# A change to a kernel

A Trainium2 kernel in raw Bass. Each change is traced through the code before it is run; then its result is given, and at the end why.

## The inputs

From the reference program:

~~~python
D_MODEL = 1024
BATCH = 1
SEQ = 512
DEPTH = 2
DEC_BATCH = 1
DEC_SEQ = 512
PAST_LEN = 128
HEAD_DIM = 128
N_MEM = 256
MEM_HEADS = 4
MEM_WIDTH = MEM_HEADS * HEAD_DIM
DIL_GROUPS = ((128, 1), (512, 4), (2048, 16))
DIL_HEADS = 8
DIL_WIDTH = DIL_HEADS * HEAD_DIM
GLA_HEADS = 4
GLA_DK = D_MODEL // 2 // GLA_HEADS
GLA_DV = D_MODEL // GLA_HEADS
GLA_KW = GLA_HEADS * GLA_DK
GLA_VW = GLA_HEADS * GLA_DV
GLA_RANK = 16
GLA_TAU = 16.0
GLA_CHUNK = 64
BRANCH_A = DIL_WIDTH + MEM_WIDTH
BRANCH_B = GLA_VW + MEM_WIDTH
IN_A = 3 * len(DIL_GROUPS) * DIL_WIDTH + MEM_WIDTH + BRANCH_A
IN_B = 2 * GLA_KW + GLA_VW + 2 * GLA_RANK + MEM_WIDTH + BRANCH_B
N_A = (DEPTH + 1) // 2
N_B = DEPTH // 2
EPS = 1e-6
NEG = -1e30
kernel_name = 'hybrid_dilated_gla_memory_encoder'
F32 = jnp.float32
_drawn_inputs = setup_inputs
def setup_inputs(seed: int = 0) -> dict:
    key = jax.random.key(seed)
    ks = jax.random.split(key, 24)
    def w(k, shape, fan_in):
        return jax.random.normal(k, shape, F32) * (fan_in ** -0.5)
    def gain(k, shape):
        return 1.0 + 0.02 * jax.random.normal(k, shape, F32)
    return {
        'x_prompt': jax.random.normal(ks[0], (BATCH, SEQ, D_MODEL), F32),
        'x_sample': jax.random.normal(ks[1], (DEC_BATCH, DEC_SEQ, D_MODEL), F32),
        'mem_prompt': jax.random.normal(ks[2], (BATCH, N_MEM, D_MODEL), F32),
        'mem_sample': jax.random.normal(ks[3], (DEC_BATCH, N_MEM, D_MODEL), F32),
        'a_ln': gain(ks[4], (N_A, D_MODEL)),
        'a_win': w(ks[5], (N_A, D_MODEL, IN_A), D_MODEL),
        'a_mln': gain(ks[6], (N_A, D_MODEL)),
        'a_wmem': w(ks[7], (N_A, D_MODEL, 2 * MEM_WIDTH), D_MODEL),
        'a_wout': w(ks[8], (N_A, BRANCH_A, D_MODEL), BRANCH_A),
        'b_ln': gain(ks[9], (N_B, D_MODEL)),
        'b_win': w(ks[10], (N_B, D_MODEL, IN_B), D_MODEL),
        'b_wg_f': w(ks[11], (N_B, GLA_RANK, GLA_KW), GLA_RANK),
        'b_bg_f': 0.1 * jax.random.normal(ks[12], (N_B, GLA_KW), F32),
        'b_wg_b': w(ks[13], (N_B, GLA_RANK, GLA_KW), GLA_RANK),
        'b_bg_b': 0.1 * jax.random.normal(ks[14], (N_B, GLA_KW), F32),
        'b_onorm': gain(ks[15], (N_B, GLA_DV)),
        'b_mln': gain(ks[16], (N_B, D_MODEL)),
        'b_wmem': w(ks[17], (N_B, D_MODEL, 2 * MEM_WIDTH), D_MODEL),
        'b_wout': w(ks[18], (N_B, BRANCH_B, D_MODEL), BRANCH_B),
        'lnf': gain(ks[19], (D_MODEL,)),
    }
def setup_inputs(seed=0):
    import zlib
    import numpy as np
    out = dict(_drawn_inputs(seed))
    spreads = {}
    factors = {'a_ln': 8.0,
     'a_mln': 8.0,
     'b_ln': 3.149,
     'b_bg_f': 4.2,
     'b_bg_b': 11.96,
     'b_onorm': 55.752,
     'b_mln': 23.995,
     'lnf': 8.049}
    for name, (base, spread) in spreads.items():
        noise = np.random.default_rng([zlib.crc32(name.encode()), seed]).standard_normal(out[name].shape)
        drawn = base * np.exp(spread * noise) if base else spread * noise
        out[name] = __import__('jax').numpy.asarray(drawn.astype(out[name].dtype))
    for name, factor in factors.items():
        out[name] = (out[name] * factor).astype(out[name].dtype)
    return out
~~~

## The kernel

This version passes the check below. Parts that the changes do not touch are left out, as marked.

~~~python
from contextlib import ExitStack
import numpy as np
import concourse.bass as bass
from concourse import mybir
F32 = mybir.dt.float32
F32R = mybir.dt.float32r
U32 = mybir.dt.uint32
ALU = mybir.AluOpType
ACT = mybir.ActivationFunctionType
AX = mybir.AxisListType.X
P = 128
D = 1024
KC = D // P
SEQ = 512
NS = 2
TOK = NS * SEQ
NT = TOK // P
# ... lines 18 to 20 left out
DIL_HEADS = 8
DIL_W = DIL_HEADS * HD
NG = 3
MEM_HEADS = 4
MEM_W = MEM_HEADS * HD
RES = 4
QKV_A = 3 * NG * DIL_W
GATE_A = QKV_A + MEM_W
BRANCH = 1536
FC = BRANCH // P
GLA_HEADS = 4
# ... lines 32 to 34 left out
GQ, GK, GV = 0, GLA_HEADS * GDK, 2 * GLA_HEADS * GDK
GLR = GV + GLA_HEADS * GDV
# ... lines 37 to 45 left out
OPS_ALL = OPS * (PAIRS_HEAD * DIL_HEADS + MEM_HEADS)
RING = 5
MEM_C, GLA_C = 4, 6
C_MEM = [0]
C_OUT = [0]
C_LR = C_OUT[0] + KC
C_GLA = C_LR + 1
# ... lines 53 to 58 stand in the diff
def halves(j0, per, h, c):
    return (per // 2) * h + (j0 + c) // 2
def root_start(act, out, var, var_done, root, m):
    act.wait_ge(var_done, m + 1)
    act.activation(out, var, ACT.Ln).then_inc(root, 1)
    act.wait_ge(root, 2 * m + 1)
    act.activation(out, out, ACT.Exp, scale=-0.5).then_inc(root, 1)
def root_refine(dve, r, var, tmp, root, step, m):
    dve.wait_ge(root, 2 * m + 2)
    dve.tensor_tensor(tmp, r, r, ALU.mult).then_inc(step, 1)
    dve.wait_ge(step, 4 * m + 1)
    dve.tensor_tensor(tmp, tmp, var, ALU.mult).then_inc(step, 1)
    dve.wait_ge(step, 4 * m + 2)
    dve.tensor_scalar(tmp, tmp, -0.5, 1.5, ALU.mult, ALU.add).then_inc(step, 1)
    dve.wait_ge(step, 4 * m + 3)
    dve.tensor_tensor(r, r, tmp, ALU.mult).then_inc(step, 1)
def build(nc, A):
    with ExitStack() as top:
        def sb(name, shape, dt=F32, stack=top):
            return stack.enter_context(nc.sbuf_tensor(name, shape, dt))
        def sem(name):
            return top.enter_context(nc.semaphore(name))
# ... lines 81 to 83 left out
        xt_scratch = scratch("xt_scratch", (P, KC, TOK))
        mt_scratch = scratch("mt_scratch", (P, KC, MT))
        y_scratch = [scratch(f"y_scratch{i}", (FC, P, TOK)) for i in range(2)]
# ... lines 87 to 89 left out
        s_ps = ps("s_ps", 1024)
# ... lines 91 to 99 left out
        w_hi = [sb(f"w_hi{i}", [P, FC, P], F32R) for i in range(2)]
        w_lo = [sb(f"w_lo{i}", [P, FC, P], F32R) for i in range(2)]
        ring_in = [sem("ring_in0"), sem("ring_in1")]
        hi_done, lo_done = sem("hi_done"), sem("lo_done")
        z_ready = [sem("z_ready0"), sem("z_ready1")]
        z_free = [sem("z_free0"), sem("z_free1")]
        sum_done, var_done, root, step = (sem("norm_" + n) for n in ("sum_done", "var_done", "root", "step"))
        h_done, hh_done, hl_pool, hl_dve, diag_done, row_done = (
            sem("norm_" + n) for n in ("h_done", "hh_done", "hl_pool", "hl_dve", "diag_done", "row_done"))
        acc_whole = sem("acc_whole")
        x_stored, mt_stored = sem("x_stored"), sem("mt_stored")
        dil_stored = sem("dil_y_stored")
        wv_in = [sem("wv_in0"), sem("wv_in1")]
        wkv_in = [sem("wkv_in0"), sem("wkv_in1")]
# ... lines 114 to 119 left out
        ident_in, const_in, aux_in = sem("ident_in"), sem("const_in"), sem("aux_in")
        def w_view(w, col):
            return w.rearrange("(k p) c -> p k c", p=P)[:, :, bass.ds(col, P)]
        def w_load(sp, w, col, slot, j, nk=KC):
            columns = w_view(w, col)
            need(sp, lo_done, j - 1)
            sp.dma_start(w_raw[slot][:, 0:nk, :], columns).then_inc(ring_in[slot], 16)
        def split_hi(act, j, j_half, slot, nk=KC):
            act.wait_ge(ring_in[slot], 16 * j_half + 16)
            need(act, z_ready[1], j - 1)
            act.activation(w_hi[slot][:, 0:nk, :], w_raw[slot][:, 0:nk, :], ACT.Copy).then_inc(hi_done, 1)
        def split_lo(dve, j, slot, nk=KC):
            dve.wait_ge(hi_done, j + 1)
            dve.tensor_tensor(w_lo[slot][:, 0:nk, :], w_raw[slot][:, 0:nk, :],
                              w_hi[slot][:, 0:nk, :].bitcast(F32), ALU.subtract).then_inc(lo_done, 1)
        def unit(pe, j, slot, s, hi, lo, width=SEQ, nk=KC, arrival=None):
            if s == 0:
                pe.wait_ge(lo_done, j + 1)
            need(pe, z_free[s], j)
            tok = slice(s * width, (s + 1) * width)
# ... lines 140 to 155 left out
        raw = {"A11": w_raw[0][:, 0:4, :], "A12": w_raw[0][:, 4:8, :], "A21": w_raw[1][:, 0:4, :],
               "A22": w_raw[1][:, 4:8, :], "X": w_raw[0][:, 8:12, :], "Y": w_raw[1][:, 8:12, :]}
        op_raw = [raw[n] for n in ("A11", "X", "A22", "A21", "A11", "A12", "Y")]
        strassen_sems = [nc.alloc_semaphore("dil_" + n) for n in (
            "a22_in", "a21_in", "a11_in", "a12_in", "y22_in", "s_sum", "hi_op", "lo_op", "prod", "z_act", "z_dve")]
        raw_in = strassen_sems[:5]
        s_sum, hi_op, lo_op, prod, z_act, z_dve = strassen_sems[5:]
# ... lines 163 to 168 left out
        def pair_load(sp, w, cols, j):
            def quarter(c, d):
                return w.rearrange("(k p) c -> p k c", p=P)[:, 4 * d:4 * d + 4, bass.ds(cols[c], P)]
            for n, (name, c, d) in enumerate((("A22", 1, 1), ("A21", 1, 0), ("A11", 0, 0), ("A12", 0, 1), ("Y", 1, 1))):
                part = quarter(c, d)
                need(sp, lo_op, OPS * j - 4 + max(n, 1))
                sp.dma_start(raw[name], part).then_inc(raw_in[n], 16)
        def weight_sum(pool, j, n):
            if n == 1:
# ... lines 178 to 180 left out
                pool.tensor_tensor(raw["X"], raw["A21"], raw["A22"], ALU.add).then_inc(s_sum, 1)
            if n == 2:
                pool.wait_ge(raw_in[2], 16 * j + 16)
                pool.wait_ge(s_sum, 4 * j + 1)
                pool.tensor_tensor(raw["A22"], raw["X"], raw["A11"], ALU.subtract).then_inc(s_sum, 1)
            if n == 3:
                pool.wait_ge(lo_op, OPS * j + 1)
                pool.wait_ge(s_sum, 4 * j + 2)
                pool.tensor_tensor(raw["A11"], raw["A11"], raw["A21"], ALU.subtract).then_inc(s_sum, 1)
            if n == 4:
                pool.wait_ge(raw_in[3], 16 * j + 16)
                pool.wait_ge(s_sum, 4 * j + 3)
                pool.tensor_tensor(raw["A21"], raw["A12"], raw["A22"], ALU.subtract).then_inc(s_sum, 1)
        def op_split_hi(act, j, i, u):
# ... lines 195 to 199 left out
            act.activation(op_ring(w_hi, u), op_raw[i], ACT.Copy).then_inc(hi_op, 1)
        def op_split_lo(eng, j, i, u):
            eng.wait_ge(hi_op, OPS * j + i + 1)
            eng.tensor_tensor(op_ring(w_lo, u), op_raw[i], op_ring(w_hi, u).bitcast(F32), ALU.subtract).then_inc(lo_op, 1)
# ... lines 204 to 233 left out
        eps_set = sem("eps_set")
        def norm_split(tag, xT, acc, gain, hi, lo, first_chunk, st):
# ... lines 236 to 258 left out
            def _(act):
                root_start(act, rstd[:], var[:], var_done, root, M0)
                split_hi(act, first_chunk, first_chunk // 2, first_chunk % 2)
                for n in range(N):
                    k, s = n // NS, n % NS
                    act.wait_ge(h_done, n + 1)
                    act.activation(hi[:, k, toks[s]], h[n % NB][:], ACT.Copy).then_inc(hh_done, 1)
# ... lines 266 to 268 left out
            def _(pe):
# ... lines 270 to 278 left out
                pe.wait_ge(lo_done, first_chunk + 1)
                for s in range(NS):
                    need(pe, z_free[s], first_chunk)
                slot = first_chunk % 2
# ... lines 283 to 291 left out
            def _(dve):
# ... lines 293 to 298 left out
                dve.wait_ge(step, 4 * (M0 + 1))
# ... lines 300 to 320 left out
        def prologue(xa, qkv, h_hi, h_lo, early, st):
# ... lines 322 to 474 left out
            def _(act):
# ... lines 476 to 482 left out
                def high(o):
                    for b in range(2):
                        operand_ready(act, o, b)
                        if o in (3, 4):
                            act.wait_ge(turned, N)
                        if o in (5, 6):
                            act.wait_ge(kv_done, MEM_HEADS)
                        act.activation(h_hi[:, o, 2 * b:2 * b + 2, :], place[o][:, 2 * b:2 * b + 2, :], ACT.Copy).then_inc(hh_done, 1)
                def out(n, src, dst):
                    if n >= 2:
                        act.wait_ge(kv_out[n % 2], 16 * (n // 2))
                    act.activation(out_row[n % 2], src, ACT.Copy).then_inc(kv_moved, 1)
# ... lines 495 to 539 left out
            def _(dve):
# ... lines 541 to 545 left out
                def refine(g):
                    c = GROUPS[g]
                    root_refine(dve, rstd[:, c], var[:, c], tmp[:, c], root, step, g)
                    dve.wait_ge(step, 4 * g + 4)
# ... lines 550 to 566 left out
                def sums_of(o):
                    for b in range(2):
# ... lines 569 to 584 left out
                        dve.tensor_tensor(*args, ALU.subtract).then_inc(sums_done, 1)
# ... lines 586 to 659 left out
        def evict_act(act, qkv, j, p, i, natural, func=ACT.Copy):
            c, s, bank = {0: (0, 0, CHAIN[p]), 1: (1, 1, CROSS), 2: (0, 1, CHAIN[p]), 6: (1, 0, CHAIN[p])}[i]
            act.wait_ge(prod, OPS * j + i + 1)
            for o, b in outs(qkv, p, c, s, bank, natural):
                part = act.activation(o, b, func)
            part.then_inc(z_act, 1)
        def evict_dve(dve, qkv, j, p, i, natural):
# ... lines 667 to 669 left out
            for o, b in outs(qkv, p, c, s, bank, natural):
                part = dve.tensor_tensor(o, o, b, ALU.add)
            part.then_inc(z_dve, 1)
        def dilated(qkv, work, h_hi, h_lo, y_stored, ended):
            with ExitStack() as st:
# ... lines 675 to 683 left out
                down, part = (sb(n, [P, 2, RES], stack=st) for n in ("down", "part"))
# ... lines 685 to 688 left out
                (bias_in, bias_ready, qk_done, max_done, neg_done, exp_done, p_ready, tr_done, pt_ready,
                 vtr_done, v_ready, pv_done, gate_done, y_done, stat_out, stat_in, down_done, weight_done, join_step,
                 fac_done, fac_out, fac_in, mem_in) = dil_sems = [nc.alloc_semaphore("dil_" + n) for n in (
# ... lines 692 to 710 left out
                def _(sp):
                    def store(h):
                        sp.wait_ge(y_done, NS * h + NS)
                        sp.dma_start(y_scratch[0][h], y[:]).then_inc(y_stored, 16)
# ... lines 715 to 725 left out
                    for m in range(MEM_HEADS - 1):
                        pair_load(sp, w, cols(None, m + 1), PAIRS_HEAD * H8 + m + 1)
                        if m == 0:
                            store(H8 - 1)
                            for part, there in zip(memory_views(work), (mt_scratch, k_scratch, m_row_scratch)):
                                sp.dma_start(part, there).then_inc(mem_in, 16)
# ... lines 732 to 735 left out
                def _(pool):
                    nc.clear_and_free_semaphores(ended)
                    def stats_out(h, s):
                        pool.wait_ge(exp_done, NT * h + TPS * (1 - s) + TPS)
# ... lines 740 to 863 left out
                def _(act):
                    def exps(h, n):
# ... lines 866 to 869 left out
                        act.activation(x[s][:, TPS + t, :], x[s][:, TPS + t, :], ACT.Exp, bias=both[s][:, 1, t, 0:1],
                                       accum_out=both[s][:, 1, t, 1:2]).then_inc(exp_done, 1)
# ... lines 872 to 874 left out
                    def move_probs(h, n):
# ... lines 876 to 885 left out
                        act.activation(out, turned, ACT.Copy).then_inc(pt_ready, 1)
# ... lines 887 to 936 left out
                def _(dve):
# ... lines 938 to 956 left out
                    def join(h, s):
# ... lines 958 to 962 left out
                        dve.tensor_tensor(down[:], top_[:].rearrange("p (o r) -> p o r", o=1).to_broadcast([P, 2, RES]), neg,
                                          ALU.subtract).then_inc(down_done, 1)
                        dve.wait_ge(weight_done, n + 1)
                        dve.tensor_tensor(part[:], down[:], total, ALU.mult).then_inc(join_step, 1)
                        dve.wait_ge(join_step, 4 * n + 2)
                        dve.tensor_tensor(inv[:], part[:, 0, :], part[:, 1, :], ALU.add).then_inc(join_step, 1)
# ... lines 969 to 991 left out
                    def finish(h, s):
# ... lines 993 to 996 left out
                        tok = slice(s * SEQ, (s + 1) * SEQ)
                        dve.tensor_tensor(y[:, tok], o_ps[:], gate[:, tok], ALU.mult).then_inc(y_done, 1)
# ... lines 999 to 1009 left out
                    def memory_row(k):
                        dve.wait_ge(mem_in, 16 * 3)
                        m_g, _, m_row = memory_views(work)
                        dve.scalar_tensor_tensor(out=m_g[:, k, :], in0=m_g[:, k, :], scalar=gains[:, 1, k:k + 1], in1=m_row,
                                                 op0=ALU.mult, op1=ALU.mult)
                    def head(h, before, start, slots):
                        gating = slots < SLOTS_HEAD
                        for u in range(start, slots):
                            if u > 0 and (u - 1) % OPS in (3, 4, 5):
                                evict_dve(dve, qkv, PAIRS_HEAD * h + (u - 1) // OPS, (u - 1) // OPS, (u - 1) % OPS, not gating)
# ... lines 1020 to 1031 left out
            return dil_sems
        def memory_a(qkv, work, mix_stored, mix_count, y_stored, ended):
            with ExitStack() as st:
                m_g, kT = memory_views(work)[:2]
                xT = sb("xb", [P, KC, TOK], stack=st)
# ... lines 1037 to 1042 stand in the diff
                mx, nm, l, rl = (sb("a" + n, [P, 2, 2], stack=st) for n in ("mxm", "nmm", "lm", "rlm"))
                (v_done, qk_done, max_done, neg_done, exp_done, rl_done, p_ready, tr_done,
# ... lines 1045 to 1051 stand in the diff
                    nc.clear_and_free_semaphores(ended)
                @block.sync
                def _(sp):
# ... lines 1055 to 1060 stand in the diff
                        if h < 2:
# ... lines 1062 to 1067 stand in the diff
                                sp.dma_start(x_rows[:, 4 * s:4 * s + 4, :], A[n][0].rearrange("(t p) d -> p t d", p=P)).then_inc(x_in, 16)
                    sp.wait_ge(mix_stored, mix_count)
                @block.tensor
                def _(pe):
                    def scores(h, p_):
                        N = NP * h + p_
                        s, b = p_ // 2, p_ % 2 * 512
                        need(pe, exp_done, 2 * N - 2)
                        for t in range(2):
                            tok = s * SEQ + (2 * (p_ % 2) + t) * P
                            mm = pe.matmul(s_ps[:, b + t * NMEM:b + (t + 1) * NMEM], qkv[:, 2 * h, tok:tok + P],
# ... lines 1079 to 1089 left out
                    def turn_probs(h, p_):
                        N = NP * h + p_
# ... lines 1092 to 1098 left out
                    def weighted_values(h, s):
                        pe.wait_ge(pt_ready, NP * h + 2 * s + 2)
# ... lines 1101 to 1113 left out
                    def turn_x(b):
                        if b == 0:
                            pe.wait_ge(x_in, 32)
                        if b == 1:
                            pe.wait_ge(v_ready, MEM_HEADS - 1)
                        need(pe, x_moved[b % 2], b // 2)
                        for k in range(4):
                            at = (4 * (b % 2) + k) * P
                            tr = pe.transpose((v_ps, z_ps[0])[b % 2][:, k * P:(k + 1) * P], x_rows[:, b // 2, at:at + P], ident[:])
                        tr.then_inc(x_turned, 1)
                    for h in range(MEM_HEADS):
                        for n in range(4):
                            scores(h, n)
                            values(h, n)
                            if h > 0:
# ... lines 1129 to 1145 stand in the diff
                        N = NP * h + p_
                        b = p_ % 2
                        act.wait_ge(neg_done, N + 1)
                        need(act, tr_done, N - 1)
                        for t in range(2):
                            act.activation(p[b][:, t, :], s_ps[:, b * 512 + t * NMEM:b * 512 + (t + 1) * NMEM], ACT.Exp,
                                           bias=nm[:, b, t:t + 1], scale=SCALE, accum_out=l[:, b, t:t + 1])\
                                .then_inc(exp_done, 1)
                    def move_probs(h, p_):
                        N = NP * h + p_
                        s, b = p_ // 2, p_ % 2
                        act.wait_ge(tr_done, N + 1)
                        if p_ == 0:
                            need(act, pv_done, NS * h)
# ... lines 1160 to 1165 stand in the diff
                            need(act, pv_done, NS * h)
                            act.activation(v[:], z_ps[h % 2][:].rearrange("p (t e) -> p t e", e=HD), ACT.Copy).then_inc(v_ready, 1)
                            move_probs(h, 1)
                        if n == 1:
                            move_probs(h, 2)
                        if n == 2:
                            move_probs(h, 3)
                    act.preload_act_table(ACT.Exp)
                    for h in range(MEM_HEADS):
                        for n in range(4):
                            if h > 0:
                                rest(h - 1, n)
# ... lines 1178 to 1183 stand in the diff
                            .then_inc(x_moved[1], 1)
                    rest(MEM_HEADS - 1, 0)
                    move_x(1)
# ... lines 1187 to 1196 stand in the diff
                    def softmax_in(h, p_):
                        N = NP * h + p_
                        b = p_ % 2
                        dve.wait_ge(qk_done, N + 1)
                        dve.tensor_reduce(mx[:, b, :], s_ps[:, b * 512:(b + 1) * 512].rearrange("p (t m) -> p t m", t=2),
# ... lines 1202 to 1204 left out
                    def softmax_out(h, p_):
                        N = NP * h + p_
                        b = p_ % 2
                        dve.wait_ge(exp_done, 2 * N + 2)
# ... lines 1209 to 1213 left out
                    def finish(h, s):
                        dve.wait_ge(pv_done, NS * h + s + 1)
                        if s == 0:
                            need(dve, mix_stored, mix_count + 16 * h)
                        tok = slice(s * SEQ, (s + 1) * SEQ)
                        dve.tensor_tensor(y[:, tok], o_ps[:], qkv[:, 2 * h + 1, tok], ALU.mult).then_inc(y_done, 1)
                    def rest(h, n):
                        if n == 1:
# ... lines 1222 to 1233 stand in the diff
                            .then_inc(x_moved[0], 1)
                    move_x(0)
                    move_x(2)
                    move_x(4)
                    rest(MEM_HEADS - 1, 1)
# ... lines 1239 to 1248 stand in the diff
        def memory_b(qm, gm, m_g, wkv, parts, mix_stored, y_stored):
            with ExitStack() as st:
                kT = sb("bkT", [P, MEM_HEADS, MT], stack=st)
                v = sb("bvm", [P, MT // P, HD], stack=st)
                p = [sb(f"bpm{b}", [P, 2, NMEM], stack=st) for b in range(2)]
                pT = [sb(f"bpmT{s}", [P, 2, SEQ], stack=st) for s in range(NS)]
                y_raw = [sb(f"bm_raw{b}", [P, TOK], stack=st) for b in range(2)]
                mx, nm, l, rl = (sb("b" + n, [P, 2, 2], stack=st) for n in ("mxm", "nmm", "lm", "rlm"))
                (k_done, k_moved, v_done, qk_done, max_done, neg_done, exp_done, rl_done, p_ready, tr_done,
                 pt_ready, v_ready, pv_done, y_done, y_in0, y_in1, yh, yl) = (sem("bmem_" + n) for n in (
                     "k_done", "k_moved", "v_done", "qk_done", "max_done", "neg_done", "exp_done", "rl_done",
                     "p_ready", "tr_done", "pt_ready", "v_ready", "pv_done", "y_done", "y_in0", "y_in1", "yh", "yl"))
                y_in = (y_in0, y_in1)
                NP = 4
                NY = 2 * GLA_HEADS
# ... lines 1264 to 1267 left out
                def _(sp):
                    def store(h):
                        sp.wait_ge(y_done, NS * h + NS)
                        sp.dma_start(y_scratch[1][h + (FC - MEM_HEADS)], y[:]).then_inc(y_stored, 16)
                    def fetch(f):
                        sp.wait_ge(mix_stored, 32 * (f // 2) + 32)
                        need(sp, yl, f - 1)
                        sp.dma_start(y_raw[f % 2][:], y_scratch[1][f]).then_inc(y_in[f % 2], 16)
# ... lines 1276 to 1285 left out
                def _(pe):
# ... lines 1287 to 1294 left out
                    def scores(h, p_):
# ... lines 1296 to 1300 left out
                        for t in range(2):
                            tok = s * SEQ + (2 * (p_ % 2) + t) * P
# ... lines 1303 to 1322 left out
                    def weighted_values(h, s):
                        pe.wait_ge(pt_ready, NP * h + 2 * s + 2)
# ... lines 1325 to 1352 left out
                def _(act):
                    def exps(h, p_):
# ... lines 1355 to 1358 left out
                        for t in range(2):
                            act.activation(p[b][:, t, :], s_ps[:, b * 512 + t * NMEM:b * 512 + (t + 1) * NMEM], ACT.Exp,
                                           bias=nm[:, b, t:t + 1], scale=SCALE, accum_out=l[:, b, t:t + 1])\
                                .then_inc(exp_done, 1)
                    def move_probs(h, p_):
# ... lines 1364 to 1368 left out
                        act.activation(pT[s][:, :, b * 256:(b + 1) * 256],
                                       t_ps[:, b * 512:(b + 1) * 512].rearrange("p (m q) -> p m q", q=256),
                                       ACT.Copy).then_inc(pt_ready, 1)
                    def high(f):
                        act.wait_ge(y_in[f % 2], 16 * (f // 2) + 16)
                        act.activation(parts[:, f, :], y_raw[f % 2][:], ACT.Copy).then_inc(yh, 1)
                    def rest(h, n):
                        if n == 0:
                            act.wait_ge(v_done, h + 1)
                            need(act, pv_done, NS * h)
                            act.activation(v[:], z_ps[h % 2][:].rearrange("p (t e) -> p t e", e=HD), ACT.Copy).then_inc(v_ready, 1)
# ... lines 1380 to 1400 left out
                def _(dve):
# ... lines 1402 to 1412 left out
                    def softmax_out(h, p_):
                        N = NP * h + p_
                        b = p_ % 2
                        dve.wait_ge(exp_done, 2 * N + 2)
# ... lines 1417 to 1421 left out
                    def finish(h, s):
                        dve.wait_ge(pv_done, NS * h + s + 1)
                        if s == 0:
                            need(dve, y_stored, 16 * h)
                        tok = slice(s * SEQ, (s + 1) * SEQ)
                        dve.tensor_tensor(y[:, tok], o_ps[:], gm[h][:, tok], ALU.mult).then_inc(y_done, 1)
                    def low(f):
                        dve.wait_ge(yh, f + 1)
                        dve.tensor_tensor(parts[:, NY + f, :], y_raw[f % 2][:], parts[:, f, :].bitcast(F32), ALU.subtract)\
                            .then_inc(yl, 1)
# ... lines 1432 to 1437 left out
                    for h in range(MEM_HEADS):
                        for n in range(4):
# ... lines 1440 to 1443 left out
                            if h == 0 and n == 0:
                                split_lo(dve, C_OUT[1] + 1, (C_OUT[1] + 1) % 2, nk=FC)
                            if chunk_at(4 * h + n) is not None:
                                low(chunk_at(4 * h + n))
                            if n == 3 and h + 1 < MEM_HEADS:
                                move_keys(h + 1)
# ... lines 1450 to 1461 stand in the diff
            res_in2 = sem(f"{tag}out_res_in2")
            sq_done, acc_done = sem(f"{tag}out_sq_done"), sem(f"{tag}out_acc_done")
            w = A[tag + "_wout"][0]
            C0 = C_OUT[i]
            last_stage = i == 1
            PAIRS = KC // 2
            TAIL = FC - 2
# ... lines 1469 to 1474 stand in the diff
                    g = f - ready
                    need(sp, yl, g + 1 - NB)
                    if i == 1:
                        sp.wait_ge(mem_stored[1], 16 * (g + 1 if g < 2 else MEM_HEADS))
                    elif g == 2:
                        sp.wait_ge(mem_stored[0], 16 * FC)
                    sp.dma_start(y_raw[g % NB][:], y_scratch[i][f]).then_inc(y_in[g % NB], 16)
                def pair(d2):
                    for b in range(2):
                        w_load(sp, w, (2 * d2 + b) * P, (C0 + b) % 2, C0 + 2 * d2 + b, nk=FC)
                with sp.Fori(1, PAIRS) as d2:
                    pair(d2)
                if not last_stage:
# ... lines 1488 to 1491 left out
                    sp.dma_start(xt_scratch, xT[:]).then_inc(x_stored, 16)
            @block.gpsimd
            def _(pool):
# ... lines 1495 to 1499 left out
                def add(c, b):
                    pool.wait_ge(sq_done, c + 1)
                    need(pool, acc_done, c - 1)
                    pool.tensor_tensor(acc[:], acc[:], y_raw[b][:], ALU.add).then_inc(acc_done, 1)
# ... lines 1504 to 1521 left out
            def _(pe):
                def pair(d2):
                    for n in range(4):
                        unit(pe, C0 + 2 * d2 + n // 2, (C0 + n // 2) % 2, n % 2, y_hi, y_lo, nk=FC)
                def step(b, f):
                    pe.wait_ge(lo_done, C0 + b + 1)
                    need(pe, yl, f - ready + 1)
                    for s in range(NS):
                        out, tok = first_banks[b][s], slice(s * SEQ, (s + 1) * SEQ)
                        pe.matmul(out, w_hi[(C0 + b) % 2][:, f, :], y_hi[f][:, tok], start=(f == 0), stop=False)
                        pe.matmul(out, w_hi[(C0 + b) % 2][:, f, :], y_lo[f][:, tok], start=False, stop=False)
                        mm = pe.matmul(out, w_lo[(C0 + b) % 2][:, f, :], y_hi[f][:, tok], start=False, stop=(f == FC - 1))
                        if f == FC - 1:
                            mm.then_inc(z_ready[s], 1)
                for s in range(NS):
# ... lines 1537 to 1543 stand in the diff
                with pe.Fori(1, PAIRS) as d2:
                    pair(d2)
            @block.scalar
            def _(act):
                act.preload_act_table_set("natural_log_exp_and_others")
                for f in range(ready, FC):
                    g = f - ready
                    if f == 1:
                        split_hi(act, C0 + 1, halves(C0, 2, 0, 1), (C0 + 1) % 2, nk=FC)
                    act.wait_ge(y_in[g % NB], 16 * (g // NB) + 16)
                    act.activation(y_hi[f], y_raw[g % NB][:], ACT.Copy).then_inc(yh, 1)
                def square(c, b):
                    for s in range(NS):
                        act.wait_ge(z_free[s], C0 + c + 1)
                    if isinstance(c, int) and c < 2:
                        act.wait_ge(yl, FC - ready)
                    else:
                        act.wait_ge(acc_done, c - 1)
                    out = acc if isinstance(c, int) and c == 0 else y_raw[b]
                    act.activation(out[:], xT[:, c, :] if isinstance(c, int) else xT[:, bass.ds(c, 1), :].rearrange(
                        "p o t -> p (o t)"), ACT.Square).then_inc(sq_done, 1)
                def pair(d2, end):
                    for b in range(2):
                        if not (end and b == 1):
                            split_hi(act, C0 + 2 * d2 + b + 1, halves(C0, 2, d2, b + 1), (C0 + b + 1) % 2, nk=FC)
# ... lines 1569 to 1576 left out
            def _(dve):
                for f in range(ready, FC):
# ... lines 1579 to 1581 left out
                    dve.wait_ge(yh, g + 1)
                    dve.tensor_tensor(y_lo[f], y_raw[g % NB][:], y_hi[f].bitcast(F32), ALU.subtract).then_inc(yl, 1)
                def pair(d2, end, first=False):
                    for n in range(4):
# ... lines 1586 to 1594 left out
                        z = first_banks[b][s] if first else z_ps[s][:]
# ... lines 1596 to 1604 left out
        mem_stored = [dil_stored, sem("mem_stored1")]
        gla = make_gla(nc, A, locals())
        with ExitStack() as layer:
            qkv = sb("qkv", [P, 8, TOK], stack=layer)
            y_stored = dil_stored
            work = sb("work", [P, KC * TOK], stack=layer)
            with ExitStack() as st:
# ... lines 1612 to 1614 left out
                        sb(f"ah_three{t}", [P, 3, 4, SEQ], stack=first)
                        rows += [sb(f"rows{4 * t + b}", [P, D], stack=first) for b in range(4)]
                        mg.append(sb(f"mg{t}", [P, 4, SEQ], stack=first))
                        wk += [sb(f"wk{2 * t + b}", [P, KC, P], stack=first) for b in range(2)]
                h_hi, h_lo = (sb(n, [P, OPS, 4, SEQ], F32R, stack=st) for n in ("ah_hi", "ah_lo"))
# ... lines 1620 to 1626 stand in the diff
            with ExitStack() as inner:
# ... lines 1628 to 1635 stand in the diff
            with ExitStack() as keep:
                gate = sb("g_gate", [P, 2, TOK], stack=keep)
                qm, gm, m_g, wkv = gla(hi, lo, gate, y_stored, keep)
                memory_b(qm, gm, m_g, wkv, h_parts, y_stored, mem_stored[1])
            xb = sb("xc", [P, KC, TOK], stack=layer)
# ... lines 1641 to 1647 stand in the diff
               step):
    with ExitStack() as st:
        gain = sb("f_gain", [P, D], stack=st)
        grow = sb("f_grow", [1, D], stack=st)
        rstd, var, tmp = (sb("f_" + n, [P, NT], stack=st) for n in ("rstd", "var", "tmp"))
        rows = [sb(f"f_rows{i}", [P, D], stack=st) for i in range(3)]
        g_in, g_done, g_moved, turned, moved = (sem("f_" + n) for n in ("g_in", "g_done", "g_moved", "turned", "moved"))
        M0 = 4
        stored = [sem(f"f_stored{i}") for i in range(3)]
        block = st.enter_context(nc.Block())
        turn_ps = (s_ps, t_ps)
        @block.scalar
        def _(act):
            root_start(act, rstd[:], var[:], var_done, root, M0)
            for b in range(2):
                act.wait_ge(g_done, b + 1)
                act.activation(gain[:, b * 512:(b + 1) * 512], z_ps[b][:], ACT.Copy).then_inc(g_moved, 1)
        @block.tensor
        def _(pe):
            for t in range(NT):
                pe.wait_ge(acc_whole, NS + t // 4 + 1)
                mm = pe.matmul(o_ps[:, t:t + 1], acc[0][:, t * P:(t + 1) * P], ones[:, 0:1], start=True, stop=True)
# ... lines 1670 to 1680 left out
        def _(dve):
            for s in range(NS):
                tok = slice(s * SEQ, (s + 1) * SEQ)
                dve.tensor_tensor(acc[0][:, tok], acc[0][:, tok], acc[1][:, tok], ALU.add).then_inc(acc_whole, 1)
# ... lines 1685 to 1687 left out
            dve.wait_ge(step, 4 * (M0 + 1))
# ... lines 1689 to 1704 left out
def make_gla(nc, A, env):
    sb, sem, unit, w_load = env["sb"], env["sem"], env["unit"], env["w_load"]
    split_hi, split_lo, silu_pair = env["split_hi"], env["split_lo"], env["silu_pair"]
    z_ps, s_ps, t_ps, o_ps, v_ps = env["z_ps"], env["s_ps"], env["t_ps"], env["o_ps"], env["v_ps"]
# ... lines 1709 to 1711 left out
    w_raw, onorm, eps_col, y_scratch = env["w_raw"], env["onorm"], env["eps_col"], env["y_scratch"]
# ... lines 1713 to 1721 left out
    def stage(hi, lo, gate, y_stored, keep):
        with ExitStack() as st:
# ... lines 1724 to 1755 left out
            (bgh_done, bg_in, c_in, wg_zero, wg_in, x_done, min_done, abs_done, ex_done, ln_done, g_done, scan_done, dcol_done,
             dec_done, sub_done, e_done, op_done, qsub_done, qe_done, qi_done, zero_done, lev_done, mask_done, kd_ready,
             st_mm, st_done, vtr_done, v_ready, out_done, out_moved, sq_done, ssq_done, sd_done, rln_done, t_done,
             mem_in, y_done) = (sem("gla_" + n) for n in (
# ... lines 1760 to 1777 left out
            def _(sp):
                sp.dma_start(masks[:], A["c_masks"]).then_inc(c_in, 16)
                sp.dma_start(starts[:], A["c_starts"][:, 0:SEQ]).then_inc(c_in, 16)
                def store(h):
                    sp.wait_ge(y_done, 4 * h + 4)
                    for f in range(2):
                        sp.dma_start(y_scratch[1][2 * h + f], gate[:, f, :]).then_inc(y_stored, 16)
# ... lines 1785 to 1805 left out
            def _(pool):
# ... lines 1807 to 1843 left out
                pool.wait_ge(wg_in, 32 * (GLA_HEADS + 1))
            @block.tensor
            def _(pe):
# ... lines 1847 to 1853 left out
                def level(h, i):
# ... lines 1855 to 1866 left out
                    for t in range(NT):
                        tok = slice(t * P, (t + 1) * P)
# ... lines 1869 to 1899 left out
                def outputs(h, s):
                    for f, dst in enumerate((o_ps, v_ps)):
# ... lines 1902 to 1907 left out
                        for i in range(TPS):
                            t = s * TPS + i
                            tok = slice(t * P, (t + 1) * P)
# ... lines 1911 to 1968 left out
            def _(act):
# ... lines 1970 to 2003 left out
                def move_outputs(h, s):
                    for f, src in enumerate((o_ps, v_ps)):
                        act.wait_ge(out_done, 4 * h + 2 * s + f + 1)
                        act.activation(out_sb[:, s, f, :], src[:], ACT.Copy).then_inc(out_moved, 1)
# ... lines 2008 to 2021 left out
                def move(h, n):
# ... lines 2023 to 2035 left out
                    if c == Q:
                        act.activation(q[:, toks(s)], z_ps[s][:], ACT.Copy, scale=QS).then_inc(z_free[s], 1)
                    else:
                        act.activation((k if c == K else vT)[:, toks(s)], z_ps[s][:], ACT.Copy).then_inc(z_free[s], 1)
# ... lines 2040 to 2058 left out
                for s in range(NS):
                    act.wait_ge(z_ready[s], C_LR + 1)
                    act.activation(lrT[:, toks(s)], z_ps[s][0:2 * RANK, :], ACT.Copy).then_inc(z_free[s], 1)
# ... lines 2062 to 2065 left out
                for n in range(2 * NM):
# ... lines 2067 to 2076 left out
                    if c < MEM_HEADS:
                        act.activation(qm[c][:, toks(s)], z_ps[s][:], ACT.Copy).then_inc(z_free[s], 1)
# ... lines 2079 to 2081 left out
            def _(dve):
# ... lines 2083 to 2087 left out
                def log_sums(h, d):
                    for s in range(NS):
                        n = 4 * h + 2 * d + s
                        dve.wait_ge(ln_done, n + 1)
                        dve.tensor_tensor(g[d][:, toks(s)], g[d][:, toks(s)], L[s], ALU.subtract).then_inc(g_done, 1)
# ... lines 2093 to 2105 left out
                def exponents(h, n):
# ... lines 2107 to 2110 left out
                    if n == NL:
                        bf = b[FW][:].rearrange("p (t i) -> p t i", i=P)
                        dve.tensor_tensor(E[n % 2][:, 0, :].rearrange("p (t i) -> p t i", i=P),
                                          dcol[:, FW, :].rearrange("p (t o) -> p t o", o=1).to_broadcast([P, NT, P]), bf,
                                          ALU.subtract).then_inc(sub_done, 1)
# ... lines 2116 to 2130 left out
                    dve.tensor_tensor(ek[:, :, 1, :], bb[:, :, 1, :], mid_b, ALU.subtract).then_inc(sub_done, 1)
# ... lines 2132 to 2306 left out
~~~

## The check

Each version is built for the chip and then run in the instruction-level simulator with its race detector on. The run must end, and the outputs must be finite and agree with the reference within bounds. A version can fail by a data race, a semaphore race, a deadlock, NaN or inf, wrong values, a read of memory that it has not written, or a refusal by the build. The simulator fills memory that was never written with NaN and refuses most reads of bytes that still belong to an earlier tile.

## Change 1, to the kernel above

~~~diff
--- before.py
+++ after.py
@@ -53,6 +53,7 @@
 C_MEM.append(C_GLA + GLA_HEADS * GLA_C)
 C_OUT.append(C_MEM[1] + 2 * MEM_HEADS)
 C_END = C_OUT[1] + KC
+AHEAD = 4
 def need(engine, semaphore, count):
     if not isinstance(count, int) or count > 0:
         engine.wait_ge(semaphore, count)
@@ -1037,6 +1038,7 @@
                 x_rows = sb("ax_rows", [P, NT, D], stack=st)
                 x_in, x_turned, x_moved0, x_moved1 = (sem("amem_" + n) for n in ("x_in", "x_turned", "x_moved0", "x_moved1"))
                 x_moved = (x_moved0, x_moved1)
+                y_first = sb("am_raw", [P, TOK], stack=st)
                 v = sb("avm", [P, MT // P, HD], stack=st)
                 p = [sb(f"apm{b}", [P, 2, NMEM], stack=st) for b in range(2)]
                 pT = [sb(f"apmT{s}", [P, 2, SEQ], stack=st) for s in range(NS)]
@@ -1045,7 +1047,10 @@
                  pt_ready, v_ready, pv_done, y_done) = (sem("amem_" + n) for n in (
                      "v_done", "qk_done", "max_done", "neg_done", "exp_done", "rl_done",
                      "p_ready", "tr_done", "pt_ready", "v_ready", "pv_done", "y_done"))
+                parts = sb("ay_b", [P, 2 * AHEAD, TOK], F32R, stack=st)
+                y_in, yh, yl = (sem("amem_" + n) for n in ("y_in", "yh", "yl"))
                 NP = 4
+                CHUNK_AT, WEIGHTS_AT = {2: 0, 5: 1, 9: 2, 13: 3}, 14
                 block = st.enter_context(nc.Block())
                 @block.gpsimd
                 def _(pool):
@@ -1055,6 +1060,11 @@
                     def store(h):
                         sp.wait_ge(y_done, NS * h + NS)
                         sp.dma_start(y_scratch[0][h + (FC - MEM_HEADS)], y[:]).then_inc(y_stored, 16)
+                    def fetch(f):
+                        need(sp, yl, f)
+                        sp.dma_start(y_first[:], y_scratch[0][f]).then_inc(y_in, 16)
+                    sp.wait_ge(mix_stored, mix_count)
+                    fetch(0)
                     for h in range(MEM_HEADS):
                         b = h % 2
                         sp.wait_ge(v_done, h + 1)
@@ -1062,6 +1072,8 @@
                             sp.dma_start(w_raw[b][:, 0:KC, :], w_view(A["a_wmem"][0], MEM_W + (h + 2) * HD)).then_inc(wv_in[b], 16)
                         else:
                             sp.dma_start(w_raw[b][:], w_view(A["a_wout"][0], b * P)).then_inc(ring_in[b], 16)
+                        if h + 1 < AHEAD:
+                            fetch(h + 1)
                         store(h)
                         if h == 0:
                             for s, n in enumerate(("x_prompt", "x_sample")):
@@ -1129,17 +1141,37 @@
                                 rest(h - 1, n)
                             if n >= 2:
                                 turn_probs(h, n - 2)
+                    def project(s, f):
+                        if f == 0:
+                            pe.wait_ge(lo_done, C_OUT[0] + 1)
+                            pe.wait_ge(exp_done, 2 * NP * MEM_HEADS - 2 + 2 * s)
+                        pe.wait_ge(yl, f + 1)
+                        slot, tok = C_OUT[0] % 2, slice(s * SEQ, (s + 1) * SEQ)
+                        pe.matmul(s_ps[:, tok], w_hi[slot][:, f, :], parts[:, f, tok], start=(f == 0), stop=False)
+                        pe.matmul(s_ps[:, tok], w_hi[slot][:, f, :], parts[:, AHEAD + f, tok], start=False, stop=False)
+                        pe.matmul(s_ps[:, tok], w_lo[slot][:, f, :], parts[:, f, tok], start=False, stop=False)
                     turn_x(0)
                     turn_x(1)
+                    project(0, 0)
                     rest(MEM_HEADS - 1, 0)
-                    for b in range(2, 6):
-                        turn_x(b)
+                    turn_x(2)
+                    turn_x(3)
+                    project(0, 1)
+                    turn_x(4)
+                    turn_x(5)
                     rest(MEM_HEADS - 1, 1)
-                    for b in range(6, 10):
-                        turn_x(b)
+                    project(0, 2)
+                    turn_x(6)
+                    turn_x(7)
+                    project(0, 3)
+                    turn_x(8)
+                    turn_x(9)
                     rest(MEM_HEADS - 1, 2)
-                    for b in range(10, 2 * NT):
-                        turn_x(b)
+                    for f in range(AHEAD):
+                        project(1, f)
+                        if f < 3:
+                            turn_x(10 + 2 * f)
+                            turn_x(11 + 2 * f)
                 @block.scalar
                 def _(act):
                     def exps(h, p_):
@@ -1160,6 +1192,9 @@
                         act.activation(pT[s][:, :, b * 256:(b + 1) * 256],
                                        t_ps[:, b * 512:(b + 1) * 512].rearrange("p (m q) -> p m q", q=256),
                                        ACT.Copy).then_inc(pt_ready, 1)
+                    def high(f):
+                        act.wait_ge(y_in, 16 * f + 16)
+                        act.activation(parts[:, f, :], y_first[:], ACT.Copy).then_inc(yh, 1)
                     def rest(h, n):
                         if n == 0:
                             act.wait_ge(v_done, h + 1)
@@ -1178,6 +1213,10 @@
                             exps(h, n)
                             if n == 3:
                                 move_probs(h, 0)
+                            if 4 * h + n in CHUNK_AT:
+                                high(CHUNK_AT[4 * h + n])
+                            if 4 * h + n == WEIGHTS_AT:
+                                split_hi(act, C_OUT[0], 0, 0, nk=FC)
                     def move_x(b):
                         act.wait_ge(x_turned, b + 1)
                         act.activation(xT[:, 4:8, b // 2 * P:(b // 2 + 1) * P], z_ps[0][:].rearrange("p (k i) -> p k i", k=4), ACT.Copy)\
@@ -1187,10 +1226,12 @@
                     rest(MEM_HEADS - 1, 1)
                     move_x(3)
                     move_x(5)
+                    move_x(7)
                     rest(MEM_HEADS - 1, 2)
+                    move_x(9)
                     act.wait_ge(v_done, MEM_HEADS)
-                    split_hi(act, C_OUT[0], 0, 0, nk=FC)
-                    for b in range(7, 2 * NT, 2):
+                    split_hi(act, C_OUT[0] + 1, 0, 1, nk=FC)
+                    for b in range(11, 2 * NT, 2):
                         move_x(b)
                 @block.vector
                 def _(dve):
@@ -1222,12 +1263,20 @@
                             finish(h, 0)
                         if n == 3:
                             finish(h, 1)
+                    def low(f):
+                        dve.wait_ge(yh, f + 1)
+                        dve.tensor_tensor(parts[:, AHEAD + f, :], y_first[:], parts[:, f, :].bitcast(F32), ALU.subtract)\
+                            .then_inc(yl, 1)
                     for h in range(MEM_HEADS):
                         for n in range(4):
                             softmax_in(h, n)
                             if h > 0:
                                 rest(h - 1, n)
                             softmax_out(h, n)
+                            if 4 * h + n in CHUNK_AT:
+                                low(CHUNK_AT[4 * h + n])
+                            if 4 * h + n == WEIGHTS_AT:
+                                split_lo(dve, C_OUT[0], 0, nk=FC)
                     def move_x(b):
                         dve.wait_ge(x_turned, b + 1)
                         dve.tensor_copy(xT[:, 0:4, b // 2 * P:(b // 2 + 1) * P], v_ps[:].rearrange("p (k i) -> p k i", k=4))\
@@ -1239,10 +1288,11 @@
                     move_x(6)
                     move_x(8)
                     rest(MEM_HEADS - 1, 3)
-                    split_lo(dve, C_OUT[0], 0, nk=FC)
-                    for b in range(10, 2 * NT, 2):
+                    move_x(10)
+                    split_lo(dve, C_OUT[0] + 1, 1, nk=FC)
+                    for b in range(12, 2 * NT, 2):
                         move_x(b)
-            return xT
+            return xT, parts
         def load_key_value(sp, wkv, h):
             for c in range(2):
                 sp.dma_start(wkv[h % 2][:, c, :, :], w_view(A["b_wmem"][0], c * MEM_W + h * HD)).then_inc(wkv_in[h % 2], 16)
@@ -1450,12 +1500,12 @@
                     rest(MEM_HEADS - 1, 1)
                     rest(MEM_HEADS - 1, 3)
                     low(NY - 1)
-        def output_projection(i, xT, acc, acc_last, y_a, y_b, st, ready=0):
+        def output_projection(i, xT, acc, acc_last, y_a, y_b, raw, st, ready):
             tag = "ab"[i]
-            y_hi, y_lo = ([y_a[:, KC * part + f, :] for f in range(KC)] + [y_b[:, (FC - KC) * part + f, :] for f in range(FC - KC)]
-                          for part in range(2))
+            in_a, in_b = ([[y_[:, n * part + f, :] for f in range(n)] for part in range(2)] for y_, n in ((y_a, KC), (y_b, FC - KC)))
+            y_hi, y_lo = (in_b[part] + in_a[part] if i == 0 else in_a[part] + in_b[part] for part in range(2))
             NB = 3
-            y_raw = [sb(tag + "y_raw", [P, TOK], stack=st), acc_last, y]
+            y_raw = [raw, acc_last, y]
             res = sb(tag + "res", [P, 2, TOK], stack=st) if i == 1 else None
             y_in = [sem(f"{tag}y_in{b}") for b in range(NB)]
             yh, yl, res_in = (sem(f"{tag}out_" + n) for n in ("yh", "yl", "res_in"))
@@ -1469,6 +1519,8 @@
             block = st.enter_context(nc.Block())
             rin = (res_in, res_in2)
             first_banks = [[z_ps[s][:] for s in range(NS)], [s_ps[:, s * SEQ:(s + 1) * SEQ] for s in range(NS)]]
+            if i == 0:
+                first_banks.reverse()
             @block.sync
             def _(sp):
                 for f in range(ready, FC):
@@ -1537,7 +1589,8 @@
                     pe.wait_ge(z_free[s], C0)
                 for f in range(TAIL):
                     for b in range(2):
-                        step(b, f)
+                        if not (i == 0 and b == 0 and f < AHEAD):
+                            step(b, f)
                 for b in range(2):
                     for f in range(TAIL, FC):
                         step(b, f)
@@ -1620,7 +1673,7 @@
                 with ExitStack() as inner:
                     pro_sems = prologue(work[:].rearrange("p (k t) -> p k t", k=KC), qkv, h_hi, h_lo, rows + mg + wk, inner)
                 dil_sems = dilated(qkv, work, h_hi, h_lo, y_stored, pro_sems)
-            xb = memory_a(qkv, work, y_stored, 16 * DIL_HEADS, y_stored, dil_sems + strassen_sems)
+            xb, y_first = memory_a(qkv, work, y_stored, 16 * DIL_HEADS, y_stored, dil_sems + strassen_sems)
         with ExitStack() as layer:
             h_parts = sb("b_parts", [P, 2 * KC, TOK], F32R, stack=layer)
             hi, lo = h_parts[:, 0:KC, :], h_parts[:, KC:2 * KC, :]
@@ -1628,8 +1681,10 @@
                 sb("xb_home", [P, KC, TOK], stack=inner)
                 acc = [sb(f"xb_acc{b}", [P, TOK], stack=inner) for b in range(2)]
                 with ExitStack() as st:
-                    y_b = sb("ay_b", [P, 2 * FC - 2 * KC, TOK], F32R, stack=st)
-                    output_projection(0, xb, *acc, h_parts, y_b, st)
+                    y_raw = sb("ay_raw", [P, TOK], stack=st)
+                    sb("ay_room", [P, 9760], stack=st)
+                    sb("ay_home", [P, 2 * AHEAD, TOK], stack=st)
+                    output_projection(0, xb, *acc, h_parts, y_first, y_raw, st, ready=AHEAD)
                 with ExitStack() as st:
                     norm_split("bn", xb, acc, 2, hi, lo, C_LR, st)
             y_stored = sem("gla_y_stored")
@@ -1641,7 +1696,8 @@
             acc = [sb(f"xc_acc{b}", [P, TOK], stack=layer) for b in range(2)]
             with ExitStack() as st:
                 y_b = sb("by_b", [P, 2 * FC - 2 * KC, TOK], F32R, stack=st)
-                output_projection(1, xb, *acc, h_parts, y_b, st, ready=2 * GLA_HEADS)
+                y_raw = sb("by_raw", [P, TOK], stack=st)
+                output_projection(1, xb, *acc, h_parts, y_b, y_raw, st, ready=2 * GLA_HEADS)
             final_norm(nc, A, xb, acc, sb, sem, ident, ones, s_ps, t_ps, o_ps, z_ps, acc_whole, sum_done,
                        var_done, root, step)
 def final_norm(nc, A, xT, acc, sb, sem, ident, ones, s_ps, t_ps, o_ps, z_ps, acc_whole, sum_done, var_done, root,
~~~

### Trace

1. The hunks in order:
- `AHEAD = 4`.
- `memory_a` gains SBUF `y_first` ("am_raw"), `parts` ("ay_b", F32R, 8 rows) and semaphores `y_in`, `yh`, `yl`.
- SP gains an early `mix_stored` wait and `fetch(0..3)`.
- PE gains `project(s, f)` into `s_ps`, called between the `turn_x` calls.
- ACT gains `high` and an early `split_hi` of chunk 0, splits chunk 1 later, and moves its `move_x` calls.
- DVE gains `low` and the matching `split_lo` calls.
- `output_projection` takes `raw` and `ready`, reorders `y_hi`/`y_lo`, reverses `first_banks` for i=0, and skips `step(0, f)` for f<4.
- The caller adds `ay_raw`, `ay_room`, `ay_home`, and passes `ready=AHEAD`.

2. Does `parts` keep its bytes after `memory_a` closes its stack? Offsets after the top tiles in `memory_a`:
- `qkv` ends at 32768, `work` 65536, `xb` 98304, `x_rows` 131072, `am_raw` 135168.
- `v` (MT=512, so 2048 B) ends at 137216, `p` 141312, `pT` 149504.
- Four `[P,2,2]` tiles are 16 B each; at 32 B granularity they take 128, so `parts` starts at 149632 and ends at 182400.

In the later stack, `h_parts` ends at 65536, `xb_home` 98304, two acc 106496, `ay_raw` 110592. `ay_room` is 9760*4 = 39040, giving 149632. `ay_home` covers exactly `parts`. The constant fits only a 32 B granularity, and `xb_home` already relies on the same stacking. Nothing touches the room or the home by name.

3. Is there space? The highest end in the changed stages is 182400 above the top tiles. The passing `dilated` stage holds `qkv`, `work`, `h_hi`, `h_lo`: 65536 + 2*57344 = 180224, plus its own unprinted tiles. The difference is 2176 B, against at least `down`, `part` and the left-out buffers. The full total cannot be formed from the printed lines, so the point stays slightly open. Three more semaphores are a small growth.

4. Fetch chain. `sp.wait_ge(mix_stored, 128)` precedes `fetch(0)`, so DRAM rows 0..3 are stored; no new store can raise that semaphore before this wait, since SP itself issues them. `fetch(f)` waits `yl >= f`; `low(f-1)` waited `yh >= f`, so both readers of `y_first` are finished. `y_in` is waited at 16f+16 with only one DMA outstanding, which meets the Trainium skill's DMA page on shared semaphores. Clean for f=0, 1 and 3.

5. Can the SP order deadlock?
- `fetch(1)` needs `v_done` 1 (PE trip 3) and `yl` 1 (DVE trip 2); `high(1)` is at trip 5.
- `fetch(2)` follows `store(0)` (`y_done` 2, from `rest(0,3)` at trip 7) and `v_done` 2 (trip 7); `high(2)` is at trip 9.
- `fetch(3)` follows `store(1)` (`y_done` 4, trip 11) and `v_done` 3 (trip 11); `high(3)` is at trip 13.

Each need lies earlier than the waiter. `finish(2,0)` at trip 13 wants `mix_stored` 160, from `store(1)`, already issued before `fetch(3)`.

6. Weights. SP loads `w_raw[0]` after `v_done` 3 with `ring_in[0]` 16. ACT's `split_hi(act, 0, 0, 0)` at trip 14 waits 16 and writes `w_hi[0]`; no other split of chunk 0 exists in this stage, and `z_ready[1]` at count -1 is no wait. DVE's `split_lo` raises `lo_done` to 1. Chunk 1 waits `ring_in[1]` 16, loaded after `v_done` 4, which is the same count `halves(0, 2, 0, 1)` = 0 gave. With `ready=4` the `f == 1` split on ACT no longer fires, so it is not split twice; the DVE counterpart, lines 1579 to 1581, is left out.

7. Do the `project` writes hit live scores? Bank 0 holds scores of N=14, bank 1 of N=15. `project(0,0)` waits `exp_done` 30, exactly two increments for N=0..14; `project(1,0)` waits 32. The max read precedes the exp through `neg_done`. ACT may still read bank 1 while bank 0 is written, which is a different bank. `start` is set at f=0 only, one group per bank; intervening transposes go to `v_ps`, `z_ps[0]` and `t_ps`. The PSUM page of the Trainium skill makes `first_mm` clearing per bank, so the group survives.

8. Operands: `high` writes F32R rows f, `low` writes rows 4+f; `project` waits `yl >= f+1`, covering both. In the projection `in_b[part]` indexes `4*part+f`, matching `AHEAD + f`.

9. Transposition order, PE against ACT and DVE.
- t2/t3 need moves 0/1.
- t4/t5 need moves 2/3: move 3 follows ACT's `rest(3,1)`, which waits for turned probabilities. The caller `rest(3,0)` on PE is before t2; its body is partly hidden, but the old order also placed t5 before PE's `rest(3,1)`, so this dependence is unchanged.
- t7 needs move 5; t8 needs move 6, after DVE's `rest(3,1)`, fed by PE work before t6.
- t9 needs move 7, which ACT now issues before `rest(3,2)`. PE reaches `rest(3,2)` only after t9, so ACT is free to serve it.
- t11 needs move 9, after ACT's `rest(3,2)`.
- t12 needs move 10, placed before `split_lo` of chunk 1; that waits for `split_hi`, itself after move 9.
- t13 needs move 11, after `split_hi`. t14 and t15 need moves 12 and 13.

No cycle appears. `project(0,0)` needs `exp_done` 30 and `lo_done` 1, both from loop trips needing only turns up to N=13, issued in the PE loop.

10. Projection, i=0. Reversal makes b=0 use `s_ps`, b=1 use `z_ps`. `step(0,4)` continues with start=False; `step(1,0)` starts in `z_ps`, whose last `move_x` readers ended with the block. `step(1, f<4)` waits `lo_done` 2, produced earlier, and `yl` of zero or less. Eviction reads `first_banks[b][s]`, the same list. `unit` for j=2 waits `z_free[s] >= 2`, covering chunk 1, which now sits in `z_ps`.

11. Fetches of f=4 and 5 go to `ay_raw` and `acc_last`, rows stored by `dilated`. The g=2 fetch writes `y`, still being stored by the last memory head; `sp.wait_ge(mem_stored[0], 192)` comes first. f=8 is later still. For i=1, `in_a + in_b` equals the old lists and `by_raw` follows `by_b` as before.

12. The riskiest new access is PE reading `parts` through the old handle after its stack closed; the byte sum 149632 and `ay_home` close it. The remaining doubts are the unprinted SBUF total and the left-out DVE lines. No certain fault was found, so a pass is forecast.

Verdict before the run: it passes the check (chance of passing: 82 in 100).

### Result

The version passed the check. It also gave the right result on a Trainium2 chip.

## Why change 1 passed

A near version failed with a data race:

~~~text
RaceCondition: Single-core race (core 0)
READ(ay_b) without proper synchronization with prior op WRITE(ay_raw) that updates ay_in0 to 16, but this READ only waited on ay_in0 >= 0 since its last clear or decrement (16 increments before that are not counted). The prior op is SDMA packets on HWDGE queue of SP (qSPDynamicHW) engines 0,1,2,3,4,5,6,7,8,9,10,11,12,13,14,15 (#266 on engine 0).
Prior Instruction I-6057 :  SP DMACopy out=[dt.float32@ay_raw_set:[[1024, 128], [1, 1024]]] in=[dt.float32@y_scratch0_set+524288:[[1024, 128], [1, 1024]]] queue=qSPDynamicHW mode=Copy oob_is_err=True cce_op=AluOpType.bypass single_packet=False ant_dge_precooked=True  update:S[ay_in0]+=16
[cut]
~~~

From that version to this one:

~~~diff
--- before.py
+++ after.py
@@ -1501,10 +1501,10 @@
                     rest(MEM_HEADS - 1, 3)
                     low(NY - 1)
-        def output_projection(i, xT, acc, acc_last, y_a, y_b, st, ready=0):
+        def output_projection(i, xT, acc, acc_last, y_a, y_b, raw, st, ready):
             tag = "ab"[i]
             in_a, in_b = ([[y_[:, n * part + f, :] for f in range(n)] for part in range(2)] for y_, n in ((y_a, KC), (y_b, FC - KC)))
             y_hi, y_lo = (in_b[part] + in_a[part] if i == 0 else in_a[part] + in_b[part] for part in range(2))
             NB = 3
-            y_raw = [sb(tag + "y_raw", [P, TOK], stack=st), acc_last, y]
+            y_raw = [raw, acc_last, y]
             res = sb(tag + "res", [P, 2, TOK], stack=st) if i == 1 else None
             y_in = [sem(f"{tag}y_in{b}") for b in range(NB)]
@@ -1682,7 +1682,8 @@
                 acc = [sb(f"xb_acc{b}", [P, TOK], stack=inner) for b in range(2)]
                 with ExitStack() as st:
-                    sb("ay_room", [P, 8192], stack=st)
+                    y_raw = sb("ay_raw", [P, TOK], stack=st)
+                    sb("ay_room", [P, 9760], stack=st)
                     sb("ay_home", [P, 2 * AHEAD, TOK], stack=st)
-                    output_projection(0, xb, *acc, h_parts, y_first, st, ready=AHEAD)
+                    output_projection(0, xb, *acc, h_parts, y_first, y_raw, st, ready=AHEAD)
                 with ExitStack() as st:
                     norm_split("bn", xb, acc, 2, hi, lo, C_LR, st)
@@ -1696,5 +1697,6 @@
             with ExitStack() as st:
                 y_b = sb("by_b", [P, 2 * FC - 2 * KC, TOK], F32R, stack=st)
-                output_projection(1, xb, *acc, h_parts, y_b, st, ready=2 * GLA_HEADS)
+                y_raw = sb("by_raw", [P, TOK], stack=st)
+                output_projection(1, xb, *acc, h_parts, y_b, y_raw, st, ready=2 * GLA_HEADS)
             final_norm(nc, A, xb, acc, sb, sem, ident, ones, s_ps, t_ps, o_ps, z_ps, acc_whole, sum_done,
                        var_done, root, step)
~~~

The fragile place is `parts`, still read through `y_first` after the `memory_a` stack closed. Recounted above the top tiles, taking 32 B slots for the small tiles, it lies at 149632 to 182400. Nothing in the next stage may be written there. `y_raw = sb("ay_raw", [P, TOK], stack=st)` now comes first, at 106496 to 110592. `sb("ay_room", [P, 9760], stack=st)` adds 39040 bytes and ends at 149632, and `ay_home` covers exactly `parts`.

The near version had `sb("ay_room", [P, 8192], stack=st)`, so `ay_home` ended at 172032. `output_projection` then allocated its raw buffer after it, at 172032 to 176128. That is inside rows 5 and 6 of `parts`, the low parts of f=1 and f=2.

Its message names WRITE(ay_raw) from `y_scratch0_set+524288`. With 131072 elements per row that is row 4, the first fetch with `ready=AHEAD`. The raced READ(ay_b) is likely `step(1, 1)` or `step(1, 2)`: `need(pe, yl, f - ready + 1)` gives no wait for f below 4.

The rule comes from code and message: a tile read through an old handle needs bytes that no later tile writes before, or unordered with, the last such read. The message shows only that nothing ordered the pair.

The trace in hindsight. The forecast was right. Steps 2 and 12 decided it, with the byte sum that the near failure turns on.

One side count in step 9 is off: "needing only turns up to N=13". `need(act, tr_done, N - 1)` at N=14 asks for 13 turns, which is N=0 to 12. The conclusion stands.

Step 3 left the SBUF total open, and the result settles it: the build accepted it. Steps 6, 9 and 10 leaned partly on left-out lines: the DVE `split_lo` in `output_projection`, the PE `rest` body and the eviction waits. The pass shows no double split and no cycle. Step 2 inferred the 32 B slots from the constant 9760; the pass agrees but does not print them.

To carry over. When a tile is read through its old handle after its stack closes, add up the bytes of every later allocation in that stage, including those made inside a called function after the placeholder, and check that none that overlaps it is written before, or unordered with, the last such read.
